# A change to a kernel

A Trainium2 kernel in raw Bass. Each change is traced through the code before it is run; then its result is given, and at the end why.

## The inputs

From the reference program:

~~~python
D_MODEL = 1024
BATCH = 1
SEQ = 1024
DEPTH = 1
DEC_BATCH = 1
DEC_SEQ = 64
PAST_LEN = 2048
CHUNK = 64
RET_HEADS = 4
RET_DK = 128
RET_DV = 128
RET_WIDTH = RET_HEADS * RET_DV
SB_HEADS = 8
SB_HEAD_DIM = 64
SB_WIDTH = SB_HEADS * SB_HEAD_DIM
MIX_WIDTH = RET_WIDTH + SB_WIDTH
IN_WIDTH = 2 * RET_HEADS * RET_DK + 2 * RET_WIDTH + 3 * SB_WIDTH
SB_BLOCK = 128
ROPE_BASE = 10000.0
N_GROUPS = 4
EXPERTS_PER_GROUP = 4
N_EXPERTS = N_GROUPS * EXPERTS_PER_GROUP
TOP_K_IN_GROUP = 2
D_EXPERT = 512
DEEPNORM_ALPHA = (2.0 * DEPTH) ** 0.25
DEEPNORM_BETA = (8.0 * DEPTH) ** -0.25
LN_EPS = 1e-5
kernel_name = 'hymba_retention_stickbreaking_hmoe_stream_step'
~~~

The reference program's inputs, by name, type and shape:

~~~text
x_prompt: float32 [1, 1024, 1024]
x_sample: float32 [1, 64, 1024]
cache_sb_k: float32 [1, 1, 8, 2048, 64]
cache_sb_v: float32 [1, 1, 8, 2048, 64]
state_ret: float32 [1, 1, 4, 128, 128]
c_prompt: float32 [1, 1024]
c_sample: float32 [1, 1024]
w_in: float32 [1, 1024, 3584]
w_out: float32 [1, 1024, 1024]
ret_norm_g: float32 [1, 512]
sb_norm_g: float32 [1, 512]
w_ada_mix: float32 [1, 1024, 3072]
b_ada_mix: float32 [1, 3072]
ln_mix_g: float32 [1, 1024]
ln_mix_b: float32 [1, 1024]
w_ada_ffn: float32 [1, 1024, 3072]
b_ada_ffn: float32 [1, 3072]
ln_ffn_g: float32 [1, 1024]
ln_ffn_b: float32 [1, 1024]
w_group: float32 [1, 1024, 4]
b_group: float32 [1, 4]
w_router: float32 [1, 1024, 16]
b_router: float32 [1, 16]
w_e_gate: float32 [1, 16, 1024, 512]
w_e_up: float32 [1, 16, 1024, 512]
w_e_down: float32 [1, 16, 512, 1024]
~~~

## The kernel

This version passes the check below. Parts that the changes do not touch are left out, as marked.

~~~python
from contextlib import ExitStack
import numpy as np
import concourse.bass as bass
from concourse import mybir
ALU = mybir.AluOpType
ACT = mybir.ActivationFunctionType
AX = mybir.AxisListType
F32 = mybir.dt.float32
F32R = mybir.dt.float32r
BF16 = mybir.dt.bfloat16
I32 = mybir.dt.int32
P = 128
D = 1024
KC = D // P
SEQ = 1024
DEC = 64
PAST = 2048
TILES = SEQ // P + 1
LAST = TILES - 1
TOK = SEQ + DEC
RET_HEADS = 4
SB_HEADS = 8
PAIRS = SB_HEADS // 2
HD = 64
EXPERTS = 16
F = 512
FC = F // P
ALPHA = 2.0 ** 0.25
EPS = 1e-5
NEG = -1.0e30
CHUNK_SCALE = HD ** -0.5
MAX_BLOCKS = 33
ARENA = 53104
SMALLS = 608 + 1552 + 2560
EXPERT_W = 2 * KC * F + FC * D
LOG_GAMMA = np.log1p(-np.exp2(-5.0 - np.arange(RET_HEADS)))
STEPS_BEFORE = [0, 9, 18, 27, 39, 48, 57, 66]
C_IDENT = 0
C_CAUSAL = 128
C_NEG = C_CAUSAL + 128
C_NEGS = C_NEG + 128
C_GQ = C_NEGS + 64
C_GK = C_GQ + 4
C_TRI = C_GK + 4
C_FIRST = C_TRI + 128
C_VALID = C_FIRST + 4
C_LIMIT = C_VALID + TILES
C_MAIN = C_LIMIT + 8
C_COS = C_MAIN
C_SIN = C_COS + TILES * 64
C_END = C_SIN + TILES * 128
# ... lines 52 to 75 left out
    def __init__(self, eng, sem):
        self.eng, self.sem, self.n = eng, sem, 0
    def __call__(self, ins):
        ins.then_inc(self.sem, 1)
        self.n += 1
        self.eng.wait_ge(self.sem, self.n)
def rows_of(t):
    return P if t < LAST else DEC
def attention_groups():
    groups = []
    for pair in range(PAIRS):
        for i in range(SEQ // P):
            hi = i + 1
            while hi > 0:
                lo = max(0, hi - 4)
                groups.append((pair, i, list(range(lo, hi)), hi == i + 1, lo == 0))
                hi = lo
        for lo, hi in ((13, 17), (9, 13), (5, 9), (1, 5), (0, 1)):
            groups.append((pair, LAST, list(range(lo, hi)), hi == 17, lo == 0))
    return groups
def stream_step(nc, a):
# ... lines 97 to 100 left out
    with ExitStack() as ctx:
        with nc.sbuf_tensor("smalls", [P, SMALLS], F32) as smalls, nc.sbuf_tensor("arena", [P, ARENA - SMALLS], F32) as arena:
            pass
        psum = [ctx.enter_context(nc.psum_tensor(f"psum{i}", [P, 2, 512], F32)) for i in range(4)]
        def bank(i):
            return psum[i // 2][:, i % 2, :]
        def sem(name):
            return ctx.enter_context(nc.semaphore(name))
        top = [0]
        def region(n):
            off = top[0]
            top[0] += n
            return off
        def view(off, *dims, dt=F32):
            n = int(np.prod(dims))
            v = smalls[:, off:off + n] if off < SMALLS else arena[:, off - SMALLS:off - SMALLS + n]
            if dt is not F32:
                v = v.bitcast(dt)
            names = "abcd"[:len(dims)]
            if len(dims) == 1:
                return v
            return v.rearrange(f"p ({' '.join(names)}) -> p {' '.join(names)}",
                               **{k: d for k, d in zip(names, dims)})
        r_const = region(608)
        r_small = region(1552)
        r_tmp = region(2560)
        r_a = region(8704)
        r_w = region(8192)
        r_m = region(9216)
        r_sq = region(4352)
        r_b = region(17920)
# ... lines 132 to 135 left out
        def named(places, dt):
            named_ctx = ExitStack()
            tensors, at = {}, 0
            for name, off, n in places:
                if off > at:
                    named_ctx.enter_context(nc.sbuf_tensor(f"before_{name}", [P, off - at], F32))
                tensors[name] = named_ctx.enter_context(nc.sbuf_tensor(name, [P, n], dt))
                at = off + n
            named_ctx.close()
            return tensors
        raw = named([("raw_odd", r_a, EXPERT_W), ("raw_even", r_m, EXPERT_W)], F32)
        split = named(split_places, F32R)
        projected_f = named([("hT", r_a, KC * TOK), ("win", r_w, 8192)], F32)
        projected_s = named([("x_low", r_a, KC * TOK), ("win_low", r_w, 8192), ("win_high", r_m, 9 * D),
                             ("x_high", r_b + 8960, KC * TOK)], F32R)
        cst = view(r_const, C_MAIN)
        rot = view(r_sq, C_END - C_MAIN)
        ident = cst[:, C_IDENT:C_IDENT + 128]
        small = [r_small]
        def tiny(*dims, dt=F32):
            off = small[0]
            small[0] += int(np.prod(dims))
            assert small[0] <= r_small + 1552
            return view(off, *dims, dt=dt)
# ... lines 160 to 191 left out
        tok_i = tiny(9, dt=I32)
        tile_i = tiny(9, dt=I32)
        xt = view(r_m, 9, D)
        mixed = view(r_m, 9, D)
        hT, x_low, x_high = [t[:].rearrange("p (k n) -> p k n", k=KC)
                             for t in (projected_f["hT"], projected_s["x_low"], projected_s["x_high"])]
        mixT = view(r_a, KC, TOK)
        ada_b = [view(r_b + 4096 * i, KC, 512) for i in range(4)]
        ada_m = [view(r_m + 4096 * i, KC, 512) for i in range(2)]
        ada_rows = view(r_sq + C_END - C_MAIN, 2048)
        bias_row = view(r_sq + C_END - C_MAIN, 2, 512)
        row_out = view(r_sq + C_END - C_MAIN + 1024, 2, 512)
        ada_acc = view(r_m + 8192, 2, 512)
        win, win_low = [[t[:, 4096 * i:4096 * i + 4096].rearrange("p (k n) -> p k n", k=KC) for i in range(2)]
                        for t in (projected_f["win"], projected_s["win_low"])]
        win_high = projected_s["win_high"][:].rearrange("p (k n) -> p k n", k=9)[:, 0:KC, 512:1024]
        wout = view(r_w, KC, D)
        qhT = view(r_b, 4, TOK)
        khT = view(r_b + 4352, 4, TOK)
        kh = view(r_b + 8704, 9, 4, 128)
        vr = view(r_b + 13312, 9, 4, 128)
        sqT = view(r_sq, 4, TOK)
        skT = view(r_b, 4, TOK)
        sv = view(r_b + 4352, 9, 512)
# ... lines 216 to 219 left out
        U = view(r_tmp, 2, 4, 128)
# ... lines 221 to 231 left out
        s_wout, s_state = sem("wout_in"), sem("state_in")
        s_dv, s_po = sem("dve_steps"), sem("pool_steps")
        s_pH, s_pL = sem("operand_high"), sem("operand_low")
# ... lines 235 to 253 left out
        s_qk, s_sig, s_scan, s_wm = [sem(n) for n in ("scores_ready", "sigmoids_ready", "scan_done", "weights_ready")]
        s_wt, s_wte, s_wtd = sem("attention_turned"), sem("turned_copied_by_act"), sem("turned_copied_by_dve")
        s_pv, s_ov = sem("values_summed"), sem("sb_out_copied")
        s_sbv, s_sbr = sem("sb_variance"), sem("sb_rstd")
        s_brow, s_x5 = sem("row_tables_in"), [sem(f"x_again_in{i}") for i in range(2)]
        s_op, s_ope, s_ve1, s_nm1, s_ve2, s_nm2 = [sem(n) for n in
            ("out_projected", "out_read", "ln_variance", "ln_shift", "ln0_variance", "ln0_shift")]
# ... lines 261 to 284 left out
        NG = len(groups)
        per_pair = NG // PAIRS
        pieces = ((0, 4, 3), (4, 8, 11), (8, 9, 16))
        def width(s):
            _, i, tl, _, _ = groups[s]
            return sum(64 if (i == LAST and t == 16) else 128 for t in tl)
        def heads(s):
            return 2 if groups[s][1] < LAST else 1
        def piece_cols(piece):
            t0, t1_, _ = pieces[piece]
            return slice(t0 * P, t0 * P + (t1_ - t0 - 1) * P + rows_of(t1_ - 1))
# ... lines 296 to 306 left out
        LATE = (PAIRS - 1, 2)
        scans = [sum(heads(v) for v in range(s + 1)) for s in range(NG)]
        ring_no, by_act, by_dve = {}, {}, {}
        last_in_bank = {}
        before, place = {}, {}
        def enter(entry, evict, banks=None):
            ring_no[entry] = len(ring_no) + 1
            if banks is None:
                banks = (min((4, 5), key=lambda b: ring_no.get(last_in_bank.get(b), 0)),)
            place[entry] = banks[0]
            before[entry] = [last_in_bank[b] for b in banks if b in last_in_bank]
            evict[entry] = len(evict) + 1
            for b in banks:
                last_in_bank[b] = entry
        for s in range(NG + 3):
            if 2 <= s < NG + 2:
                enter(("weights", s - 2), by_act, (4, 5) if heads(s - 2) * width(s - 2) > 512 else None)
            if s == NG:
                enter(("ret", 0), by_act, (7,))
            for name, table_at in (("cache", cache_at), ("sums", sums_at), ("scales", scales_at)):
                if s in table_at:
                    enter((name,) + table_at[s], by_dve)
        enter(("sums",) + LATE, by_dve)
        for t in range(1, TILES):
            enter(("ret", t), by_act, (7,))
            if t == 3:
                enter(("scales",) + LATE, by_dve)
        col_of = [0, 512, 1024, 2048, 1536, 2560, 3072]
        reader = ["D", "D", "A", "A", "D", "A", "A"]
        steps = []
        for g in range(7):
            if g == 3:
# ... lines 339 to 341 left out
        NS = len(steps)
# ... lines 343 to 345 left out
        for g, _, _ in steps:
# ... lines 347 to 352 left out
        split_no = {}
        def split_event(kind, i, c):
            split_no[kind, i, c] = len(split_no)
            events.append(("split", kind, i, c))
# ... lines 357 to 385 left out
                        events.append(("ret", ret_i))
                        if k + 1 < STEPS_BEFORE[4]:
                            ret_within.setdefault(k + 1, []).append(ret_i)
                        ret_i += 1
        N_TURN = turn_no
        assert N_TURN == 27
        def ada_src(j):
            w = w_ada_mix if j < 6 else w_ada_ffn
            return w[0, :, (j % 6) * 512:(j % 6 + 1) * 512].rearrange("(k p) n -> p k n", p=P)
        def ret_pos(i):
            return i // 4, i % 4
        def gamma_chunk(t, h):
            return float(np.exp(LOG_GAMMA[h] * rows_of(t)))
# ... lines 399 to 412 left out
        def weights(t, off=0):
            return [t[:, off:off + 4096].rearrange("p (k n) -> p k n", k=KC),
                    t[:, off + 4096:off + 8192].rearrange("p (k n) -> p k n", k=KC),
                    t[:, off + 8192:off + 12288].rearrange("p (k n) -> p k n", k=FC)]
        def chunk(w3, c):
            if c < 4:
                return w3[c // 2][:, c % 2 * 4:c % 2 * 4 + 4, :]
            return w3[2][:, 2 * (c - 4):2 * (c - 4) + 2, :]
# ... lines 421 to 437 left out
        def rtiny(*dims, dt=F32):
            off = rt[0]
            rt[0] += int(np.prod(dims))
            assert rt[0] <= r_tmp + 2560
            return view(off, *dims, dt=dt)
# ... lines 443 to 484 left out
        def turned_weights(s):
            b, n, H = place["weights", s], len(groups[s][2]) * P, heads(s)
            if H * width(s) > 512:
                return psum[2]
            return bank(b)[:, 0:H * n].rearrange("p (h q) -> p h q", h=H)
        def wait_copied(eng, entry):
            if entry in by_act:
                eng.wait_ge(s_wte, by_act[entry])
            else:
                eng.wait_ge(s_wtd, by_dve[entry])
        def norm_scalars(step, G, r, col):
            c = slice(col, col + 1)
            step(G.tensor_tensor(ln_rstd[0:r, c], ln_ve[0:r, c], mhalf[0:r, 0:1], ALU.pow))
            step(G.tensor_tensor(ln_nmr[0:r, c], ln_mv[0:r, col, 0:1], ln_rstd[0:r, c], ALU.mult))
            return G.tensor_scalar(ln_nmr[0:r, c], ln_nmr[0:r, c], -1.0, None, ALU.mult)
        block = ctx.enter_context(nc.Block())
        @block.sync
        def _(sp):
# ... lines 503 to 513 left out
            def load_win(g):
                if g >= 2:
                    sp.wait_ge(s_proj, STEPS_BEFORE[g - 1])
                sp.dma_start(win[g % 2], w_in[0, :, col_of[g]:col_of[g] + 512].rearrange("(k p) n -> p k n", p=P)
                             ).then_inc(s_win[g % 2], 16)
            def load_ada(j):
                if j < 6:
                    sp.wait_ge(s_lt, 24)
                    sp.wait_ge(s_adat, 4)
                else:
                    sp.wait_ge(s_acc, 2 * (j - 5))
                sp.dma_start(ada_m[j % 2], ada_src(j)).then_inc(s_adaM[j % 2], 16)
                if j >= 6:
                    sp.wait_ge(s_rowo, 2 * (j - 5))
                b = (b_ada_mix if j < 6 else b_ada_ffn)[0:1, (j % 6) * 512:(j % 6 + 1) * 512]
                sp.dma_start(bias_row[0:1, j % 2], b).then_inc(s_bias[j % 2], 16)
# ... lines 530 to 565 left out
            def load_cache(pair):
                if pair:
                    sp.wait_ge(s_wt, ring_no["cache", pair - 1, 3])
                for hh in range(2):
                    for q in range(4):
                        sp.dma_start(kc[:, q, :, hh, :], cache_k[0, 0, 2 * pair + hh, 512 * q:512 * q + 512].rearrange(
                            "(t p) d -> p t d", p=P)).then_inc(s_kc[0], 16)
                if pair:
                    sp.wait_ge(s_pv, per_pair * pair)
                for hh in range(2):
                    for q in range(4):
                        sp.dma_start(vc[:, q, :, hh, :], cache_v[0, 0, 2 * pair + hh, 512 * q:512 * q + 512].rearrange(
                            "(t p) d -> p t d", p=P)).then_inc(s_kc[1], 16)
            load_cache(0)
            sp.dma_start(wout, w_out[0].rearrange("(k p) n -> p k n", p=P)).then_inc(s_wout, 16)
            for pair in range(1, PAIRS):
                load_cache(pair)
            sp.wait_ge(s_pv, NG - 4)
            for i in range(2):
                sp.wait_ge(s_modw[i], 16 * 8)
            sp.wait_ge(s_vo, 16 * TILES)
            def mod_row(ada, s, part):
                return mod_rows[ada, s:s + 1, part * D:(part + 1) * D].to_broadcast([P, D])
            for slot, src in enumerate((mod_row(0, 0, 2), mod_row(0, 1, 2), mod_row(1, 0, 1), mod_row(1, 1, 1),
# ... lines 590 to 592 left out
                sp.dma_start(rows5[:, slot, :], src).then_inc(s_brow, 16)
            sp.wait_ge(s_pv, NG)
            def load_x(t):
                r = rows_of(t)
                if t >= 2:
                    sp.wait_ge(s_ve1, t - 1)
                src = x_prompt[0, t * P:t * P + r, :] if t < LAST else x_sample[0]
                sp.dma_start(xin[0:r, t % 2, :], src).then_inc(s_x5[t % 2], 16)
            def store_5(t):
                r = rows_of(t)
                sp.wait_ge(s_x1, t + 1)
                sp.dma_start(x1_dram[t * P:t * P + r, :], x1[0:r, t % 2, :]).then_inc(s_x1o[t % 2], 16)
                sp.wait_ge(s_h2, t + 1)
                sp.dma_start(h2_dram[t * P:t * P + r, :], h2[0:r, t % 2, :]).then_inc(s_h2o[t % 2], 16)
            load_x(0)
            load_x(1)
            def load_expert(e, k):
                for i, w in enumerate((w_e_gate, w_e_up, w_e_down)):
                    sp.dma_start(raw_w[k][i], w[0, e].rearrange("(k p) n -> p k n", p=P)).then_inc(s_e[k][i], 16)
            for t in range(TILES):
                if t + 2 < TILES:
                    load_x(t + 2)
                if t == 3:
                    sp.wait_ge(s_wt, ring_no["ret", LAST])
                    load_expert(0, 0)
                store_5(t)
            sp.wait_ge(s_op, TILES)
            load_expert(1, 1)
            sp.wait_ge(s_lg, 9)
            sp.wait_ge(s_x1o[0], 16 * 5)
            sp.wait_ge(s_h2o[0], 16 * 5)
            sp.wait_ge(s_x1o[1], 16 * 4)
            sp.wait_ge(s_h2o[1], 16 * 4)
# ... lines 626 to 659 left out
        def _(pe):
            pe_last = [None]
            def mm(*x, **y):
                pe_last[0] = nc.tensor.matmul(*x, **y)
                return pe_last[0]
# ... lines 665 to 696 left out
            def split_products(out, x_high, x_low, w_high, w_low, start, stop):
                mm(out, x_high, w_high, start=start, stop=False)
                mm(out, x_high, w_low, start=False, stop=False)
                return mm(out, x_low, w_high, start=False, stop=stop)
# ... lines 701 to 795 left out
            def qk(s):
                pair, i, tl, first, _ = groups[s]
                if s >= 2:
                    pe.wait_ge(s_sig, 2 * s - 2)
                z = psum[s % 2]
                w = width(s)
                if i < LAST:
                    for a_ in range(2):
                        mm(z[:, a_, 0:w], sqT[64 * a_:64 * a_ + 64, pair, i * P:(i + 1) * P],
                           skT[64 * a_:64 * a_ + 64, pair, tl[0] * P:tl[0] * P + w], start=True, stop=not first)
                    if first:
                        for a_ in range(2):
                            mm(z[:, a_, w - P:w], half_ident, half_neg, start=False, stop=True)
                else:
                    for hh in range(2):
                        q = sqT[64 * hh:64 * hh + 64, pair, SEQ:SEQ + DEC]
                        zz = z[64 * hh:64 * hh + 64, 0]
                        if first:
                            wait_copied(pe, ("cache", pair, 3))
                            mm(zz[:, 0:w - DEC], q, kTs[64 * hh:64 * hh + 64, tl[0] * P:PAST], start=True, stop=True)
                            mm(zz[:, w - DEC:w], q, skT[64 * hh:64 * hh + 64, pair, SEQ:SEQ + DEC],
                               start=False, stop=False, skip_group_check=True)
                        else:
                            mm(zz[:, 0:w], q, kTs[64 * hh:64 * hh + 64, tl[0] * P:tl[0] * P + w],
                               start=True, stop=True)
                    if first:
                        mm(z[:, 0, w - DEC:w], half_ident, half_negs, start=False, stop=True, skip_group_check=True)
                pe_last[0].then_inc(s_qk, 1)
            def bank_free(entry):
                for e in before[entry]:
                    wait_copied(pe, e)
            def weights_turn(s):
                _, i, tl, _, _ = groups[s]
                pe.wait_ge(s_wm, scans[s])
                bank_free(("weights", s))
                for a_ in range(heads(s)):
                    for j, t in enumerate(tl):
                        r = 64 if (i == LAST and t == 16) else P
                        last = nc.tensor.transpose(turned_weights(s)[0:r, a_, j * P:(j + 1) * P],
                                                   beta[:, s % 3, a_, j * P:j * P + r], ident)
                last.then_inc(s_wt, 1)
            def cache_turn(pair, n):
                pe.wait_ge(s_kc[0], 128 * (pair + 1))
                bank_free(("cache", pair, n))
                for j in range(4):
                    last = nc.tensor.transpose(bank(place["cache", pair, n])[:, j * P:(j + 1) * P],
                                               kc[:, n, j].rearrange("p h d -> p (h d)"), ident)
                last.then_inc(s_wt, 1)
            def ret_turn(t):
                r = rows_of(t)
                bank_free(("ret", t))
                for k in range(4):
                    last = nc.tensor.transpose(bank(7)[:, k * P:k * P + r], mixed[0:r, t, k * P:(k + 1) * P],
                                               ident[0:r, 0:r])
                last.then_inc(s_wt, 1)
            def head_sums(pair, piece):
                t0, t1_, _ = pieces[piece]
                pe.wait_ge(s_sq, 3 * pair + piece + 1)
                bank_free(("sums", pair, piece))
                for t in range(t0, t1_):
                    r = rows_of(t)
                    c0 = (t - t0) * P
                    last = mm(bank(place["sums", pair, piece])[0:r, 2 * (t - t0):2 * (t - t0) + 2], squares[:, c0:c0 + r], head_ones,
                              start=True, stop=True)
                last.then_inc(s_wt, 1)
            def head_scales(pair, piece):
                t0, t1_, _ = pieces[piece]
                pe.wait_ge(s_sbr, 3 * pair + piece + 1)
                bank_free(("scales", pair, piece))
                for t in range(t0, t1_):
                    r = rows_of(t)
                    c0 = (t - t0) * P
                    for a_ in range(2):
                        h = 2 * pair + a_
                        last = mm(bank(place["scales", pair, piece])[64 * a_:64 * a_ + 64, c0:c0 + r],
                                  sb_rstd[0:r, t, h:h + 1].to_broadcast([r, 64]), ident[0:r, 0:r], start=True, stop=True)
                last.then_inc(s_wt, 1)
            def values(s):
                pair, i, tl, first, last_group = groups[s]
# ... lines 875 to 881 left out
                for j, t in enumerate(tl):
                    st, sp_ = (first and j == 0), (last_group and j == len(tl) - 1)
                    for a_ in range(2):
# ... lines 885 to 891 left out
                        else:
                            last = mm(oa[:, 0:DEC], vc[:, t // 4, t % 4, a_, :], wT[:, s % 2, 0, j, 64 * a_:64 * a_ + 64],
                                      start=st, stop=sp_)
                last.then_inc(s_pv, 1)
            def out_part(t, hh, ks):
                r = rows_of(t)
                for k in ks:
                    last = mm(psum[t % 2][0:r, hh, :], mixT[:, k, t * P:t * P + r],
                              wout[:, k, hh * 512:(hh + 1) * 512], start=(k == 0), stop=(k == KC - 1))
                return last
            pe.wait_ge(s_mr, 9)
            qk(0)
            for s in range(NG + 3):
                if 2 <= s < NG + 2:
                    weights_turn(s - 2)
# ... lines 907 to 910 left out
                if s == NG:
                    pe.wait_ge(s_scan, scans[NG - 1])
                    ret_turn(0)
                if s in cache_at:
                    cache_turn(*cache_at[s])
                if s in sums_at:
                    head_sums(*sums_at[s])
                if s in scales_at:
                    head_scales(*scales_at[s])
                if s == NG + 1:
                    wait_copied(pe, ("ret", 0))
                    wait_copied(pe, ("scales", 2, 2))
                    pe.wait_ge(s_wout, 16)
                    out_part(0, 0, range(7))
            out_part(0, 1, range(7))
            head_sums(*LATE)
            def h2_turned(t):
                r = rows_of(t)
                pe.wait_ge(s_h2, t + 1)
                if t:
                    pe.wait_ge(s_hte, t)
                for k in range(KC):
                    last = nc.tensor.transpose(psum[2][:, k // 4, (k % 4) * P:(k % 4) * P + r],
                                               h2[0:r, t % 2, k * P:(k + 1) * P], ident[0:r, 0:r])
                last.then_inc(s_ht, 1)
            def logits(t):
                r = rows_of(t)
                pe.wait_ge(s_hte, t + 1)
                if t == 0:
                    pe.wait_ge(s_router, 64)
                for k in range(KC):
                    last = mm(bank(6)[0:r, t * 20:t * 20 + 20], h2T[:, k, 0:r], router_w[:, k, :],
                              start=(k == 0), stop=(k == KC - 1))
                last.then_inc(s_lg, 1)
            for t in range(TILES):
                if t >= 2:
                    pe.wait_ge(s_ope, t - 1)
                for piece, (t0, _, _) in enumerate(pieces):
                    if t == t0:
                        wait_copied(pe, ("scales", PAIRS - 1, piece))
                if t:
                    wait_copied(pe, ("ret", t))
                for hh in range(2):
                    if hh == 0 and 2 * t + 1 < TILES:
                        ret_turn(2 * t + 1)
                    last = out_part(t, hh, range(KC) if t else (7,))
                    if (t, hh) == (1, 0):
                        head_scales(*LATE)
                    if hh == 0 and 2 * t + 2 < TILES:
                        ret_turn(2 * t + 2)
                    if hh == 1:
                        last.then_inc(s_op, 1)
                    elif t >= 3:
                        logits(t - 3)
                if t == 2:
                    wait_copied(pe, ("scales",) + LATE)
                if t >= 2:
                    h2_turned(t - 2)
# ... lines 969 to 988 left out
            def block_turn(b):
                pe.wait_ge(s_hg, 16 * (b + 1))
                for k in range(KC):
                    last = nc.tensor.transpose(psum[1][:, k // 4, (k % 4) * P:(k % 4 + 1) * P],
                                               hg[:, k * P:(k + 1) * P], ident)
                last.then_inc(s_htr, 1)
# ... lines 995 to 1038 left out
        def _(act):
            A = nc.scalar.activation
# ... lines 1041 to 1055 left out
            def turned(n, g, t):
                r = rows_of(t)
                dst = (qhT, khT, None, None, None, skT)[g]
                act.wait_ge(s_tr, n + 1)
                b = bank(3 if n % 2 == 0 else 7)
                A(dst[:, :, t * P:t * P + r], b.rearrange("p (h c) -> p h c", h=4)[:, :, 0:r], ACT.Copy).then_inc(s_tre, 1)
            for ev in events:
                if ev[0] == "proj":
# ... lines 1064 to 1085 left out
                    elif g == 5:
                        if t == 0:
                            act.wait_ge(s_mr, 9)
                        if t >= 2:
                            act.wait_ge(s_ko[t % 2], 16 * (t // 2))
                            act.wait_ge(s_tr, 18 + t - 1)
                        A(nat[t % 2][0:r].rearrange("p h d -> p (h d)"), b[0:r], ACT.Copy).then_inc(s_freeA, 1)
                    elif g == 6:
                        A(sv[0:r, t], b[0:r], ACT.Copy).then_inc(s_freeA, 1)
                elif ev[0] == "split":
                    _, kind, i, c = ev
                    if kind == "x":
                        act.wait_ge(s_ro, 36)
                        rows = slice(i * P, i * P + rows_of(i))
                        A(x_high[:, :, rows], hT[:, :, rows], ACT.Copy).then_inc(s_pH, 1)
                    else:
                        if c == 0:
                            act.wait_ge(s_win[i % 2], 16 * (i // 2 + 1))
                            act.wait_ge(s_proj, STEPS_BEFORE[i])
                        A(win_high[:, c, :], win[i % 2][:, c, :], ACT.Copy).then_inc(s_pH, 1)
                elif ev[0] == "turn":
                    turned(*ev[1:])
# ... lines 1108 to 1113 left out
                elif ev[0] == "ret":
                    i = ev[1]
                    if i < 36:
# ... lines 1117 to 1120 left out
                        if i == 0:
                            act.wait_ge(s_rope, 18)
                            act.wait_ge(s_tr, 18)
                        A(kvs[:, i % 2], bank(6)[:, 0:128], ACT.Copy, scale=gamma_chunk(t, h)).then_inc(s_kvs, 1)
                    if i >= 1:
                        j = i - 1
# ... lines 1127 to 1129 left out
                        if j == 0:
                            act.wait_ge(s_rowo, 16)
                        A(mixed[0:r, t, h * P:(h + 1) * P], bank(5)[0:r, 0:128], ACT.Copy).then_inc(s_oev, 1)
            def copy_weights(s):
                _, i, tl, _, _ = groups[s]
                act.wait_ge(s_wt, ring_no["weights", s])
                if s >= 2:
                    act.wait_ge(s_pv, s - 1)
                H = heads(s)
                n_full = len(tl) - (i == LAST and tl[-1] == 16)
                src = turned_weights(s)
                last = A(wT[:, s % 2, 0:H, 0:n_full].rearrange("p h t q -> p h (t q)"), src[:, 0:H, 0:n_full * P], ACT.Copy)
                if n_full < len(tl):
                    last = A(wT[0:64, s % 2, 0, n_full], src[0:64, 0, n_full * P:n_full * P + P], ACT.Copy)
                last.then_inc(s_wte, 1)
            def copy_ret(t):
                r = rows_of(t)
                act.wait_ge(s_wt, ring_no["ret", t])
                for k in range(4):
                    last = A(mixT[:, k, t * P:t * P + r], bank(7)[:, k * P:k * P + r], ACT.Copy, scale=colv[:, 64 + k:65 + k])
                last.then_inc(s_wte, 1)
            def square(pair, piece):
                cols = piece_cols(piece)
                n = 3 * pair + piece
                act.wait_ge(s_ov, 9 * pair + pieces[piece][1])
                if n:
                    act.wait_ge(s_wt, ring_no[("sums",) + divmod(n - 1, 3)])
                A(squares[:, 0:cols.stop - cols.start], mixT[:, 4 + pair, cols], ACT.Square).then_inc(s_sq, 1)
            act.wait_ge(s_ko[0], 80)
            act.wait_ge(s_ko[1], 64)
            for s in range(NG + 4):
                if s < NG:
                    w, H = width(s), heads(s)
                    z = psum[s % 2][:, 0:H, 0:w]
                    act.wait_ge(s_qk, s + 1)
                    if s >= 3:
                        act.wait_ge(s_wm, scans[s - 3 + (not groups[s - 3][4])])
                    A(left[:, s % 3, 0:H, 512 - w:512], z, ACT.Sigmoid, scale=-CHUNK_SCALE).then_inc(s_sig, 1)
                    if s >= 3:
                        act.wait_ge(s_wt, ring_no["weights", s - 3])
                    A(beta[:, s % 3, 0:H, 0:w], z, ACT.Sigmoid, scale=CHUNK_SCALE).then_inc(s_sig, 1)
                if 2 <= s < NG + 2:
                    copy_weights(s - 2)
                if s == NG:
                    copy_ret(0)
                if s in squares_at:
                    square(*squares_at[s])
            square(*LATE)
            for t in range(TILES + 2):
                for v in (2 * t + 1, 2 * t + 2):
                    if v < TILES:
                        copy_ret(v)
                v = t - 1
                if 0 <= v < TILES:
                    r = rows_of(v)
                    act.wait_ge(s_nm2, v + 1)
                    if v >= 2:
                        act.wait_ge(s_h2o[v % 2], 16 * (v // 2))
# ... lines 1188 to 1191 left out
                if v >= 0:
                    r = rows_of(v)
                    act.wait_ge(s_ht, v + 1)
                    if v:
                        act.wait_ge(s_lg, v)
                    A(h2T[:, :, 0:r], psum[2].rearrange("p a (c q) -> p (a c) q", q=P)[:, :, 0:r], ACT.Copy).then_inc(s_hte, 1)
                if t < TILES:
                    r = rows_of(t)
# ... lines 1200 to 1206 left out
            def high_parts(k, cs, loads=None):
                for c in cs:
                    if loads is not None and c in (0, 2, 4):
                        act.wait_ge(s_e[k][c // 2], loads)
                    A(chunk(high_w, c), chunk(raw_w[k], c), ACT.Copy).then_inc(s_wH, 1)
            act.wait_ge(s_h2, TILES)
            high_parts(0, range(6), 16)
# ... lines 1214 to 1216 left out
            act.wait_ge(s_htr, 1)
            A(h_high.rearrange("p (a c) q -> p a (c q)", a=2), psum[1][:], ACT.Copy).then_inc(s_hH, 1)
            act.sem_inc(s_ye, 1)
            act.sem_inc(s_ys, 16)
            def act_pair(ee, final):
                for k in range(2):
# ... lines 1223 to 1226 left out
                    with act.Fori(first, end) as b:
# ... lines 1228 to 1232 left out
                        for half in range(2):
                            act.wait_ge(s_at, 2 * b + half + 1)
                            A(a_high[:, 2 * half:2 * half + 2], bank(6 + half)[:, 0:256].rearrange(
                                "p (f q) -> p f q", f=2), ACT.Copy).then_inc(s_aH, 1)
                        act.wait_ge(s_htr, b + 2)
                        A(h_high.rearrange("p (a c) q -> p a (c q)", a=2), psum[1][:], ACT.Copy).then_inc(s_hH, 1)
                        if follows:
                            with act.If(b + 1 == end):
# ... lines 1241 to 1263 left out
        def _(dve):
            V = nc.vector
            step = Steps(dve, s_dv)
            TT, TS, STT = V.tensor_tensor, V.tensor_scalar, V.scalar_tensor_tensor
            def done(ins, s, value):
                ins.then_inc(s, 1)
                dve.wait_ge(s, value)
# ... lines 1271 to 1284 left out
            def variance(src, r, dst):
                for hh in range(2):
                    step(V.bn_stats(stats[0:r, hh, :], src[:, hh * 512:(hh + 1) * 512]))
                step(V.bn_aggr(dst, stats[0:r].rearrange("p a b -> p (a b)")))
            def batch_ln(b, t0, t1_):
                dve.wait_ge(s_xb[b], 16)
                for t in range(t0, t1_):
                    variance(xt[0:rows_of(t), t, :], rows_of(t), mv[0:rows_of(t), t, :])
                r = rows_of(t0)
                done(TS(ve[0:r, t0:t1_], mv[0:r, t0:t1_, 1], EPS, None, ALU.add), s_ve, b + 1)
                dve.wait_ge(s_rstd, b + 1)
                step(STT(nmr[0:r, t0:t1_], mv[0:r, t0:t1_, 0], -1.0, rstd[0:r, t0:t1_], ALU.mult, ALU.mult))
                for t in range(t0, t1_):
                    x = xt[0:r, t, :]
                    done(TS(x, x, rstd[0:r, t:t + 1], nmr[0:r, t:t + 1], ALU.mult, ALU.add), s_xn, t + 1)
# ... lines 1300 to 1339 left out
            def head_stats(i):
                t, h = ret_pos(i)
                dve.wait_ge(s_oev, i + 1)
                r = rows_of(t)
                V.bn_stats(ret_stats[0:r, i, :], mixed[0:r, t, h * P:(h + 1) * P]).then_inc(s_dv, 1)
                step.n += 1
            for ev in events:
# ... lines 1347 to 1375 left out
                elif ev[0] == "split":
                    _, kind, i, c = ev
                    dve.wait_ge(s_pH, split_no[ev[1:]] + 1)
                    if kind == "x":
                        if i == 0:
                            dve.wait_ge(s_proj, STEPS_BEFORE[4])
                        rows = slice(i * P, i * P + rows_of(i))
                        TT(x_low[:, :, rows], hT[:, :, rows], x_high[:, :, rows].bitcast(F32), ALU.subtract).then_inc(s_pL, 1)
                    else:
                        TT(win_low[i % 2][:, c, :], win[i % 2][:, c, :], win_high[:, c, :].bitcast(F32),
                           ALU.subtract).then_inc(s_pL, 1)
                elif ev[0] == "adaout":
                    i = ev[1]
# ... lines 1389 to 1420 left out
                    dve.wait_ge(s_rrs, 1)
                    step(STT(ret_m, ret_m, -0.5, rstd_b, ALU.mult, ALU.mult))
            dve.wait_ge(s_mr, 9)
            dve.wait_ge(s_ro, 36)
            dve.wait_ge(s_proj, NS)
            step(V.tensor_copy(bank(7)[:, 0:1], ones_col))
            def take_sums(pair, piece):
                t0, t1_, _ = pieces[piece]
                r = rows_of(t0)
                dve.wait_ge(s_wt, ring_no["sums", pair, piece])
                TS(sb_sq[0:r, t0:t1_, 2 * pair:2 * pair + 2],
                   bank(place["sums", pair, piece])[0:r, 0:2 * (t1_ - t0)].rearrange("p (t h) -> p t h", h=2),
                   1.0 / 64, EPS, ALU.mult, ALU.add).then_inc(s_wtd, 1)
            def take_scales(pair, piece):
                cols = piece_cols(piece)
                dve.wait_ge(s_wt, ring_no["scales", pair, piece])
                o = mixT[:, 4 + pair, cols]
                STT(o, o, colv[:, 68 + pair:69 + pair], bank(place["scales", pair, piece])[:, 0:cols.stop - cols.start],
                    ALU.mult, ALU.mult).then_inc(s_wtd, 1)
            def take_values(s):
                pair, i, _, _, last_group = groups[s]
                if last_group:
                    o = 9 * pair + i
                    r = rows_of(i)
                    dve.wait_ge(s_pv, s + 1)
                    V.tensor_copy(mixT[:, 4 + pair, i * P:i * P + r], bank(6)[:, 0:r]).then_inc(s_ov, 1)
            for s in range(NG + 4):
                if s >= 4:
# ... lines 1449 to 1462 left out
                if s in cache_at:
                    pair, n = cache_at[s]
                    dve.wait_ge(s_wt, ring_no["cache", pair, n])
                    if (pair, n) == (0, 0):
                        dve.wait_ge(s_ko[0], 80)
                        dve.wait_ge(s_ko[1], 64)
                    V.tensor_copy(kTs[:, n * 512:(n + 1) * 512], bank(place["cache", pair, n])).then_inc(s_wtd, 1)
                if s in sums_at:
                    take_sums(*sums_at[s])
                if s in scales_at:
                    take_scales(*scales_at[s])
            take_sums(*LATE)
            take_scales(*LATE)
            def variance_out(x, r, col, s, value):
                variance(x, r, ln_mv[0:r, col, :])
                done(TS(ln_ve[0:r, col:col + 1], ln_mv[0:r, col, 1:2], EPS, None, ALU.add), s, value)
            dve.wait_ge(s_brow, 128)
            for t in range(TILES + 1):
                v = t - 1
                if v >= 0:
                    r = rows_of(v)
                    x = t1[0:r, v % 2]
                    dve.wait_ge(s_xh, v + 1)
                    step(TT(x, x, rows5[0:r, 6], ALU.mult))
                    if v >= 2:
                        dve.wait_ge(s_x1o[v % 2], 16 * (v // 2))
                        dve.wait_ge(s_h2a, v - 1)
                    done(TT(x1[0:r, v % 2], x, rows5[0:r, 7], ALU.add), s_x1, v + 1)
                    variance_out(x1[0:r, v % 2], r, 9 + v, s_ve2, v + 1)
                if t < TILES:
                    r = rows_of(t)
                    s = int(t == LAST)
                    x = t1[0:r, t % 2]
                    dve.wait_ge(s_op, t + 1)
                    done(TT(x, psum[t % 2][0:r].rearrange("p a b -> p (a b)"), rows5[0:r, s], ALU.mult), s_ope, t + 1)
                    dve.wait_ge(s_x5[t % 2], 16 * (t // 2 + 1))
# ... lines 1499 to 1513 left out
            def wide(v, n_=4):
                return v.unsqueeze(2).to_broadcast([P, 9, n_])
            def first_max(src, mx, dst):
                step(V.tensor_reduce(mx, src, AX.X, ALU.max))
                step(TT(eq, src, wide(mx), ALU.is_equal))
                step(TT(eq, eq, firsts, ALU.mult))
                step(V.tensor_reduce(eqm, eq, AX.X, ALU.max))
                step(TT(dst, eq, wide(eqm), ALU.is_equal))
# ... lines 1522 to 1578 left out
            def low_parts(k, cs, before):
                for c in cs:
                    dve.wait_ge(s_wH, before + c + 1)
                    TT(chunk(low_w[k], c), chunk(raw_w[k], c), chunk(high_w, c).bitcast(F32), ALU.subtract).then_inc(s_wL, 1)
# ... lines 1583 to 1636 left out
        def _(pool):
            G = nc.gpsimd
# ... lines 1639 to 1670 left out
            def sb_power(pair, piece):
                t0, t1_, _ = pieces[piece]
                r = rows_of(t0)
                pool.wait_ge(s_wtd, by_dve["sums", pair, piece])
                G.tensor_tensor(sb_rstd[0:r, t0:t1_, 2 * pair:2 * pair + 2], sb_sq[0:r, t0:t1_, 2 * pair:2 * pair + 2],
                                mhalf[0:r, 0:1].unsqueeze(2).to_broadcast([r, t1_ - t0, 2]), ALU.pow).then_inc(s_sbr, 1)
# ... lines 1677 to 1741 left out
            def gather(t):
                r = rows_of(t)
                for kk, dst in enumerate((ya[t], yc[t])):
                    pool.indirect_dma_start(dst[0:r], None, y_dram,
                                            bass.IndirectOffsetOnAxis(ap=slot_i[0:r, kk, t:t + 1], axis=0)).then_inc(s_y0[t % 4], 16)
# ... lines 1747 to 1760 left out
def launch_shapes():
    return [("y_prompt", (1, SEQ, D)), ("y_sample", (1, DEC, D)), ("k_prompt", (1, 1, SB_HEADS, SEQ, HD)),
            ("v_prompt", (1, 1, SB_HEADS, SEQ, HD)), ("state_prompt", (1, 1, RET_HEADS, 128, 128)),
            ("k_sample", (1, 1, SB_HEADS, DEC, HD)), ("v_sample", (1, 1, SB_HEADS, DEC, HD)),
            ("state_sample", (1, 1, RET_HEADS, 128, 128))]
_INS = ['x_prompt', 'x_sample', 'cache_sb_k', 'cache_sb_v', 'state_ret', 'c_prompt', 'c_sample', 'w_in', 'w_out',
        'ret_norm_g', 'sb_norm_g', 'w_ada_mix', 'b_ada_mix', 'ln_mix_g', 'ln_mix_b', 'w_ada_ffn', 'b_ada_ffn',
        'ln_ffn_g', 'ln_ffn_b', 'w_group', 'b_group', 'w_router', 'b_router', 'w_e_gate', 'w_e_up', 'w_e_down']
def kernel(**inputs):
# ... lines 1770 to 1773 left out
    for name in _INS:
        arr = np.ascontiguousarray(inputs[name])
        arrays[f"in_{name}"] = arr
        args.append(nc.dram_tensor(f"in_{name}", arr.shape, mybir.dt.from_np(arr.dtype), kind="ExternalInput").ap())
    arrays["in_consts"] = shape_constants()
    args.append(nc.dram_tensor("in_consts", (P, C_END), F32, kind="ExternalInput").ap())
    for name, shape in launch_shapes():
        args.append(nc.dram_tensor(f"out_{name}", shape, F32, kind="ExternalOutput").ap())
    for name, shape, dt in (("mod_rows", (2, 2, 3 * D), F32), ("x1_rows", (TOK, D), F32), ("h2_rows", (TOK, D), F32),
                            ("expert_rows", (MAX_BLOCKS * P, D), F32)):
        args.append(nc.dram_tensor(name, shape, dt, kind="Internal").ap())
# ... lines 1785 to 1788 left out
~~~

## The check

Each version is built for the chip and then run in the instruction-level simulator with its race detector on. The run must end, and the outputs must be finite and agree with the reference within bounds. A version can fail by a data race, a semaphore race, a deadlock, NaN or inf, wrong values, a read of memory that it has not written, or a refusal by the build. The simulator fills memory that was never written with NaN and refuses most reads of bytes that still belong to an earlier tile. The race detector takes semaphore waits and drains, with what follows from them, as order. Queue order serves between TensorE's matmuls and transposes, except in the row-tile case below; on another engine it does not order a compute instruction's write after an earlier compute instruction's read, whatever the distance. It also counts as data races, when nothing orders them, two engines on one PSUM bank and 32-partition quadrant, reads included; two matmuls from different row tiles of one tiling mode into one bank and quadrant; and two Pool instructions in which different Q7 cores both read or both write the same 16 partitions, the cores being counted from each operand's start partition. A wait on an engine's compute instruction covers its earlier compute instructions. Most reads of SBUF or PSUM bytes last written under another tensor's name are refused, padding included.

## Change 1, to the kernel above

~~~diff
--- before.py
+++ after.py
@@ -146,8 +146,8 @@
         raw = named([("raw_odd", r_a, EXPERT_W), ("raw_even", r_m, EXPERT_W)], F32)
         split = named(split_places, F32R)
         projected_f = named([("hT", r_a, KC * TOK), ("win", r_w, 8192)], F32)
-        projected_s = named([("x_low", r_a, KC * TOK), ("win_low", r_w, 8192), ("win_high", r_m, 9 * D),
-                             ("x_high", r_b + 8960, KC * TOK)], F32R)
+        projected_s = named([("mix_high", r_tmp, 2 * KC * P), ("x_low", r_a, KC * TOK), ("win_low", r_w, 8192),
+                             ("win_high", r_m, 9 * D), ("wout_high", r_sq, KC * 512), ("x_high", r_b + 8960, KC * TOK)], F32R)
         cst = view(r_const, C_MAIN)
         rot = view(r_sq, C_END - C_MAIN)
         ident = cst[:, C_IDENT:C_IDENT + 128]
@@ -206,6 +206,10 @@
                         for t in (projected_f["win"], projected_s["win_low"])]
         win_high = projected_s["win_high"][:].rearrange("p (k n) -> p k n", k=9)[:, 0:KC, 512:1024]
         wout = view(r_w, KC, D)
+        wout_f = projected_f["win"][:].rearrange("p (k n) -> p k n", k=KC)
+        wout_low = projected_s["win_low"][:].rearrange("p (k n) -> p k n", k=KC)
+        wout_high = [projected_s["wout_high"][:].rearrange("p (k n) -> p k n", k=KC), win_high]
+        mix_high = projected_s["mix_high"][:].rearrange("p (i k q) -> p i k q", i=2, k=KC)
         qhT = view(r_b, 4, TOK)
         khT = view(r_b + 4352, 4, TOK)
         kh = view(r_b + 8704, 9, 4, 128)
@@ -326,9 +330,10 @@
             for name, table_at in (("cache", cache_at), ("sums", sums_at), ("scales", scales_at)):
                 if s in table_at:
                     enter((name,) + table_at[s], by_dve)
-        enter(("sums",) + LATE, by_dve)
         for t in range(1, TILES):
             enter(("ret", t), by_act, (7,))
+            if t == 1:
+                enter(("sums",) + LATE, by_dve)
             if t == 3:
                 enter(("scales",) + LATE, by_dve)
         col_of = [0, 512, 1024, 2048, 1536, 2560, 3072]
@@ -389,6 +394,21 @@
                         ret_i += 1
         N_TURN = turn_no
         assert N_TURN == 27
+        out_split_no = {}
+        for hh in range(2):
+            for k in range(KC):
+                if (hh, k) == (0, 4):
+                    out_split_no["mixed", 0] = len(split_no) + len(out_split_no) + 1
+                out_split_no["wout", hh, k] = len(split_no) + len(out_split_no) + 1
+        for t in range(1, TILES):
+            out_split_no["mixed", t] = len(split_no) + len(out_split_no) + 1
+        first_splits = {NG: [("wout", 0, 0), ("wout", 0, 1), ("wout", 0, 2)],
+                        NG + 1: [("wout", 0, 3), ("mixed", 0), ("wout", 0, 4), ("wout", 0, 5)],
+                        NG + 2: [("wout", 0, 6), ("wout", 0, 7), ("wout", 1, 0)],
+                        NG + 3: [("wout", 1, 1), ("wout", 1, 2), ("wout", 1, 3)],
+                        NG + 4: [("wout", 1, 4), ("wout", 1, 5), ("wout", 1, 6), ("wout", 1, 7)]}
+        def tile_cols(t):
+            return slice(t * P, t * P + rows_of(t))
         def ada_src(j):
             w = w_ada_mix if j < 6 else w_ada_ffn
             return w[0, :, (j % 6) * 512:(j % 6 + 1) * 512].rearrange("(k p) n -> p k n", p=P)
@@ -612,11 +632,10 @@
             for t in range(TILES):
                 if t + 2 < TILES:
                     load_x(t + 2)
-                if t == 3:
-                    sp.wait_ge(s_wt, ring_no["ret", LAST])
+                if t == LAST:
+                    sp.wait_ge(s_op, TILES)
                     load_expert(0, 0)
                 store_5(t)
-            sp.wait_ge(s_op, TILES)
             load_expert(1, 1)
             sp.wait_ge(s_lg, 9)
             sp.wait_ge(s_x1o[0], 16 * 5)
@@ -895,9 +914,12 @@
                 last.then_inc(s_pv, 1)
             def out_part(t, hh, ks):
                 r = rows_of(t)
+                cols = slice(hh * 512, (hh + 1) * 512)
                 for k in ks:
-                    last = mm(psum[t % 2][0:r, hh, :], mixT[:, k, t * P:t * P + r],
-                              wout[:, k, hh * 512:(hh + 1) * 512], start=(k == 0), stop=(k == KC - 1))
+                    if t == 0:
+                        pe.wait_ge(s_pL, out_split_no["wout", hh, k])
+                    last = split_products(psum[t % 2][0:r, hh, :], mix_high[:, t % 2, k, 0:r], x_low[:, k, tile_cols(t)],
+                                          wout_high[hh][:, k, :], wout_low[:, k, cols], k == 0, k == KC - 1)
                 return last
             pe.wait_ge(s_mr, 9)
             qk(0)
@@ -917,13 +939,6 @@
                     head_sums(*sums_at[s])
                 if s in scales_at:
                     head_scales(*scales_at[s])
-                if s == NG + 1:
-                    wait_copied(pe, ("ret", 0))
-                    wait_copied(pe, ("scales", 2, 2))
-                    pe.wait_ge(s_wout, 16)
-                    out_part(0, 0, range(7))
-            out_part(0, 1, range(7))
-            head_sums(*LATE)
             def h2_turned(t):
                 r = rows_of(t)
                 pe.wait_ge(s_h2, t + 1)
@@ -945,15 +960,13 @@
             for t in range(TILES):
                 if t >= 2:
                     pe.wait_ge(s_ope, t - 1)
-                for piece, (t0, _, _) in enumerate(pieces):
-                    if t == t0:
-                        wait_copied(pe, ("scales", PAIRS - 1, piece))
-                if t:
-                    wait_copied(pe, ("ret", t))
+                pe.wait_ge(s_pL, out_split_no["mixed", t])
                 for hh in range(2):
                     if hh == 0 and 2 * t + 1 < TILES:
                         ret_turn(2 * t + 1)
-                    last = out_part(t, hh, range(KC) if t else (7,))
+                    last = out_part(t, hh, range(KC))
+                    if (t, hh) == (0, 0):
+                        head_sums(*LATE)
                     if (t, hh) == (1, 0):
                         head_scales(*LATE)
                     if hh == 0 and 2 * t + 2 < TILES:
@@ -1148,6 +1161,24 @@
                 for k in range(4):
                     last = A(mixT[:, k, t * P:t * P + r], bank(7)[:, k * P:k * P + r], ACT.Copy, scale=colv[:, 64 + k:65 + k])
                 last.then_inc(s_wte, 1)
+            def out_high(kind, *at):
+                if kind == "wout":
+                    hh, k = at
+                    if k == 0:
+                        act.wait_ge(s_wout, 16)
+                        act.wait_ge(s_pv if hh else s_qk, NG)
+                    A(wout_high[hh][:, k, :], wout_f[:, k, hh * 512:(hh + 1) * 512], ACT.Copy).then_inc(s_pH, 1)
+                else:
+                    t, = at
+                    if t >= 2:
+                        act.wait_ge(s_op, t - 1)
+                    else:
+                        act.wait_ge(s_qk, NG)
+                    act.wait_ge(s_wte, by_act["ret", t])
+                    for piece, (t0, t1_, _) in enumerate(pieces):
+                        if t0 <= t < t1_:
+                            wait_copied(act, ("scales", PAIRS - 1, piece))
+                    A(mix_high[:, t % 2, :, 0:rows_of(t)], hT[:, :, tile_cols(t)], ACT.Copy).then_inc(s_pH, 1)
             def square(pair, piece):
                 cols = piece_cols(piece)
                 n = 3 * pair + piece
@@ -1174,11 +1205,18 @@
                     copy_ret(0)
                 if s in squares_at:
                     square(*squares_at[s])
+                for split_ in first_splits.get(s, ()):
+                    out_high(*split_)
             square(*LATE)
+            for split_ in first_splits[NG + 4]:
+                out_high(*split_)
             for t in range(TILES + 2):
-                for v in (2 * t + 1, 2 * t + 2):
-                    if v < TILES:
-                        copy_ret(v)
+                if 2 * t + 1 < TILES:
+                    copy_ret(2 * t + 1)
+                if t + 1 < TILES:
+                    out_high("mixed", t + 1)
+                if 2 * t + 2 < TILES:
+                    copy_ret(2 * t + 2)
                 v = t - 1
                 if 0 <= v < TILES:
                     r = rows_of(v)
@@ -1424,6 +1462,16 @@
             dve.wait_ge(s_ro, 36)
             dve.wait_ge(s_proj, NS)
             step(V.tensor_copy(bank(7)[:, 0:1], ones_col))
+            def out_low(kind, *at):
+                dve.wait_ge(s_pH, out_split_no[(kind,) + at])
+                if kind == "wout":
+                    hh, k = at
+                    cols = slice(hh * 512, (hh + 1) * 512)
+                    TT(wout_low[:, k, cols], wout_f[:, k, cols], wout_high[hh][:, k, :].bitcast(F32), ALU.subtract).then_inc(s_pL, 1)
+                else:
+                    t, = at
+                    TT(x_low[:, :, tile_cols(t)], hT[:, :, tile_cols(t)],
+                       mix_high[:, t % 2, :, 0:rows_of(t)].bitcast(F32), ALU.subtract).then_inc(s_pL, 1)
             def take_sums(pair, piece):
                 t0, t1_, _ = pieces[piece]
                 r = rows_of(t0)
@@ -1471,6 +1519,10 @@
                     take_sums(*sums_at[s])
                 if s in scales_at:
                     take_scales(*scales_at[s])
+                for split_ in first_splits.get(s, ()):
+                    out_low(*split_)
+            for split_ in first_splits[NG + 4]:
+                out_low(*split_)
             take_sums(*LATE)
             take_scales(*LATE)
             def variance_out(x, r, col, s, value):
@@ -1478,6 +1530,8 @@
                 done(TS(ln_ve[0:r, col:col + 1], ln_mv[0:r, col, 1:2], EPS, None, ALU.add), s, value)
             dve.wait_ge(s_brow, 128)
             for t in range(TILES + 1):
+                if t + 1 < TILES:
+                    out_low("mixed", t + 1)
                 v = t - 1
                 if v >= 0:
                     r = rows_of(v)
~~~

### Trace

1. Hunks in order.
 - `projected_s` gains "mix_high" (r_tmp, 2048 words) and "wout_high" (r_sq, 4096 words), both F32R.
 - New names `wout_f` (tensor "win"), `wout_low` ("win_low"), `wout_high` ("wout_high" and `win_high`), `mix_high`.
 - The ring moves ("sums", LATE) to after ("ret", 1).
 - `out_split_no`, `first_splits` and `tile_cols` are added.
 - Sync: `load_expert(0, 0)` moves to t == LAST behind `s_op`.
 - PE: `out_part` becomes three products per k. The early out_part calls and several waits go, and `head_sums(*LATE)` moves into t = 0.
 - Act: `out_high`, with `s_pH`. DVE: `out_low`, with `s_pL`.

2. Space. The regions start at r_const 0, r_small 608, r_tmp 2160, r_a 4720, r_w 13424, r_m 21616, r_sq 30832, r_b 35184, and end at 53104. mix_high spans 2160 to 4208, wout_high 30832 to 34928, x_high 44144 to 52848. The places are listed in rising order, so `if off > at` pads correctly. No region grows. `win_high` takes words 512:1024 of the first 8 of the 9 1024-word rows in r_m, while the retention part of `mixed` uses words 0:512 of its rows, so those two do not meet. The views for beta, wT, kc and kTs are left out; their overlap with the new buffers cannot be checked and is not judged.

3. Operand legality. The Act copies go from SBUF fp32 to SBUF F32R, and the DVE subtracts from SBUF to SBUF with `.bitcast(F32)` on the high part. `split_products` receives F32R high and low parts, as in the projection. Each output is `psum[t % 2][0:r, hh, :]`, 512 fp32, one 2 KiB bank, which is the limit the Trainium skill's PSUM page gives for a matmul. The start flag falls on the first product of k = 0 only. This is legal.

4. Counts. Let S = len(split_no). wout (0,0..3) get S+1..S+4, mixed 0 gets S+5, wout (0,4..7) S+6..S+9, wout (1,0..7) S+10..S+17, mixed 1 S+18, mixed 8 S+25. The `first_splits` lists give 3 + 4 + 3 + 3 + 4 = 17 entries in that same order. Act increments `s_pH` and DVE increments `s_pL` in that order, so the numbers agree.

5. Who wrote what `out_high("wout", 0, 0)` reads, and under which name? The source is `wout_f[:, k, hh * 512:(hh + 1) * 512]`, with `wout_f = projected_f["win"][:]`, the tensor "win". The weights arrive by `sp.dma_start(wout, w_out[0]...)`, and `wout = view(r_w, KC, D)` is unchanged. Since r_w = 13424 is above SMALLS = 4720, `view` returns a slice of `arena`. So the 8192 words per partition of r_w were last written under the name "arena", and `act.wait_ge(s_wout, 16)` makes certain that this DMA is the latest writer. The Act read goes through "win". The check refuses most reads of bytes last written under another tensor's name. Equal addresses and correct values do not answer that rule.

6. Does a line between the two rewrite those bytes under "win"? `load_win` is the printed DMA writer of "win", for the seven projection groups; the projection finishes before attention, and `s_wout` orders the wout load before this read. No changed line redefines `wout` or adds a write through `wout_f`. The refusal is met when Act reaches s == NG.

7. The same question for mixed. `out_high("mixed", 0)` reads `hT[:, :, tile_cols(t)]`, tensor "hT". The retention half was written by `copy_ret` into `mixT[:, k, ...]`, and the other half by `take_values` and `take_scales` into `mixT[:, 4 + pair, ...]`, with `mixT = view(r_a, KC, TOK)`, again "arena". This is a second cross-name read of the same kind, at s == NG + 1. `out_low` repeats both reads on DVE.

8. The new low parts themselves. `wout_low` and `x_low` are written by DVE under "win_low" and "x_low" and read by PE under the same names. `wout_high` and `mix_high` are written by Act and read under their own names. These are consistent; only the sources are not.

9. Ring order. PE now issues ret 1, out_part(0, 0), sums LATE, ret 2, then at t = 1 ret 3, out_part(1, 0), scales LATE, ret 4. The ring enters ret 1, sums LATE, ret 2, ret 3, scales LATE, ret 4. The order of `s_wt` agrees.

10. Do the new waits close a cycle? DVE after the attention loop runs `out_low` for NG+4, then `take_sums(*LATE)`, then `take_scales(*LATE)`, whose line is `dve.wait_ge(s_wt, ring_no["scales", pair, piece])`. Only afterwards does the loop issue `out_low("mixed", 1)`. PE issues `head_scales(*LATE)` at (t, hh) == (1, 0), behind `pe.wait_ge(s_pL, out_split_no["mixed", t])` at t = 1, which needs S+18. At that point DVE has given S+17, and increment 18 is `out_low("mixed", 1)`. PE waits on DVE and DVE on PE; `s_wt` stops at ret 2, short of scales LATE. Before the change PE at t = 1 waited only for scales of piece 0 and ret 1, so this cycle is new and holds on every schedule that gets so far.

11. Remaining places. `mix_high` slot reuse is guarded by `act.wait_ge(s_op, t - 1)` for t >= 2: tile 2 waits for tile 0's matmuls, tile 8 for tile 6's. `load_expert(0, 0)` at t == LAST waits `s_op` 9, which does not depend on `store_5(8)`, so the move adds no cycle. The half hh = 1 of wout_high waits `s_pv` NG, and `copy_weights(NG - 1)` sits on Act at NG + 1, before that wait at NG + 2, so it closes.

12. Weighing. Two faults are certain from printed lines: the cross-name read of step 5 and the cycle of step 10. The read comes first in execution, at Act's step NG, while the cycle needs the last attention groups and output tile 0 to be over. The forecast is a refused read of memory whose bytes belong to another tensor; should that read be accepted, a hang would follow.

Verdict before the run: it reads memory that it has not written, or goes out of bounds (chance of passing: 3 in 100).

### Result

The version read memory that it had not written, or went out of bounds.

~~~text
RuntimeError: Attempt to read data for sbuf tensor win (id: 24) accessed memory that's potentially conflicting with
  - arena (line 102, 
~~~

## Trying a fix

Steps 5 and 7 found this fault: the message's reader is "win" (id 24), the owner of the bytes "arena", line 102; the message is cut after that. Both sources need arena names. Step 10's cycle stands behind it, so the late scales move after out_low("mixed", 1).

~~~diff
--- before.py
+++ after.py
@@ -207,5 +207,5 @@
         win_high = projected_s["win_high"][:].rearrange("p (k n) -> p k n", k=9)[:, 0:KC, 512:1024]
         wout = view(r_w, KC, D)
-        wout_f = projected_f["win"][:].rearrange("p (k n) -> p k n", k=KC)
+        wout_f = wout
         wout_low = projected_s["win_low"][:].rearrange("p (k n) -> p k n", k=KC)
         wout_high = [projected_s["wout_high"][:].rearrange("p (k n) -> p k n", k=KC), win_high]
@@ -1179,5 +1179,5 @@
                         if t0 <= t < t1_:
                             wait_copied(act, ("scales", PAIRS - 1, piece))
-                    A(mix_high[:, t % 2, :, 0:rows_of(t)], hT[:, :, tile_cols(t)], ACT.Copy).then_inc(s_pH, 1)
+                    A(mix_high[:, t % 2, :, 0:rows_of(t)], mixT[:, :, tile_cols(t)], ACT.Copy).then_inc(s_pH, 1)
             def square(pair, piece):
                 cols = piece_cols(piece)
@@ -1471,5 +1471,5 @@
                 else:
                     t, = at
-                    TT(x_low[:, :, tile_cols(t)], hT[:, :, tile_cols(t)],
+                    TT(x_low[:, :, tile_cols(t)], mixT[:, :, tile_cols(t)],
                        mix_high[:, t % 2, :, 0:rows_of(t)].bitcast(F32), ALU.subtract).then_inc(s_pL, 1)
             def take_sums(pair, piece):
@@ -1525,5 +1525,4 @@
                 out_low(*split_)
             take_sums(*LATE)
-            take_scales(*LATE)
             def variance_out(x, r, col, s, value):
                 variance(x, r, ln_mv[0:r, col, :])
@@ -1533,4 +1532,6 @@
                 if t + 1 < TILES:
                     out_low("mixed", t + 1)
+                if t == 0:
+                    take_scales(*LATE)
                 v = t - 1
                 if v >= 0:
~~~

wout and mixT name the same addresses and shapes under arena, their last writer. DVE now gives increment 18 of the low parts before it waits for the late scales, so PE can reach head_scales(*LATE); the order of s_wtd is unchanged, and tile 8 needs those scales only later. The remaining risk is an overlap of mix_high or wout_high with attention buffers on left-out lines, so a pass is somewhat more likely than not. Chance of passing: 64 in 100.

The patched version was refused by the build.

~~~text
DOES NOT COMPILE: (TensorTensor: I-7953)Source Kernel "kernel:"File "kernel.py",line 1470 [INTERNAL_ERROR] [NCC_IBIR228] State buffer allocation failed: total size of tensors that need to be allocated in state buffer to execute I-7953 exceeds state buffer per-partition capacity.
Total accessed bytes per partition: 242696
Tensor details:
arena: 193536 Bytes per Partition and total of: 24772608 Bytes in SB
wout_high: 16384 Bytes per Partition and total of: 2097152 Bytes in SB
win_low: 32768 Bytes per Partition and total of: 4194304 Bytes in SB
SB partition size: 229376
[cut]
~~~

### A second try, on top of the first

The run shows that the first patch fell short; the simulator never ran, so the cycle's repair is untested. The build adds the whole tensors one instruction names: arena 193536, wout_high 16384 and win_low 32768 bytes make 242688, the message's 242696 less 8, above 229376. Reading wout through arena in out_low set it off. The mixed subtraction has the same slip: 193536 for arena, 34816 for x_low and 8192 for mix_high make 236544. The repair has to join writer and reader under small names. So wout becomes a view of "win", which the DMA then writes, and mixT becomes hT, which copy_ret, take_values and take_scales then write. The two subtractions then name at most 102400 bytes. The message is cut after the SB partition size.

~~~diff
--- before.py
+++ after.py
@@ -196,5 +196,5 @@
         hT, x_low, x_high = [t[:].rearrange("p (k n) -> p k n", k=KC)
                              for t in (projected_f["hT"], projected_s["x_low"], projected_s["x_high"])]
-        mixT = view(r_a, KC, TOK)
+        mixT = hT
         ada_b = [view(r_b + 4096 * i, KC, 512) for i in range(4)]
         ada_m = [view(r_m + 4096 * i, KC, 512) for i in range(2)]
@@ -206,5 +206,5 @@
                         for t in (projected_f["win"], projected_s["win_low"])]
         win_high = projected_s["win_high"][:].rearrange("p (k n) -> p k n", k=9)[:, 0:KC, 512:1024]
-        wout = view(r_w, KC, D)
+        wout = projected_f["win"][:].rearrange("p (k n) -> p k n", k=KC)
         wout_f = wout
         wout_low = projected_s["win_low"][:].rearrange("p (k n) -> p k n", k=KC)
~~~

Every printed writer and reader of wout and mixT now uses win or hT, so both refusals should go. The square reads hT at 34816 bytes and may write arena, 228352 together, still below 229376. The moved late scales keep the cycle open. What remains is a left-out arena read of these bytes, or an overlap of mix_high or wout_high with attention buffers; neither can be excluded. Chance of passing: 72 in 100.

The patched version passed the check.

The pass confirms that consistent names under `win` and `hT` satisfy both the naming rule and the build; it was not run on a chip. It also bears out the move of `take_scales(*LATE)`, though no run tested that alone. Addresses and values stay the same. The late scales now also wait behind `s_brow`. Try 1's "Both sources need arena names" is false: for the naming rule, writers and readers had only to share a name.

## Why change 1 failed

The deciding rule is the stated check: most reads of bytes last written under another tensor's name are refused. In the passing kernel PE read `wout` and `mixT` under `arena`, the name that their writers had used.

The second refusal adds a build rule: the tensors that one instruction names are counted whole, even where their addresses overlap, and their sum has to fit a partition. Small named tensors on both sides meet both rules.

By the code, a chip would read the same fp32 bytes behind the same `s_wout` wait, so only the checker objects to the names. The version's separate semaphore cycle would likely hang a chip (not run): a wait placed ahead of the only increment that can release it never ends. Moving `take_scales(*LATE)` behind `out_low("mixed", 1)`, in DVE's t == 0, removes it.

The trace in hindsight. Step 5 decided it. Step 10 is false in "Before the change PE at t = 1 waited only for scales of piece 0 and ret 1": the scales wait fires only when t equals 0, 4 or 8, so at t = 1 PE waited for ret 1 and, through `bank_free` in `ret_turn(3)`, for ret 2 before its products; piece 0 was waited for at t = 0. The cycle of step 10 still holds by the code. No run showed it, because the first stopped earlier and both patched versions have the late scales moved behind `out_low("mixed", 1)`. Step 7's second cross-name read follows from the code but was not reached; the patched version lacks it. Step 2 rightly left the unseen buffer overlaps open.

To carry over. When a change adds a read through a new tensor over bytes that an older view fills, check that the last writer uses the same tensor name, and that the whole tensors one instruction names fit a partition together. Where it also adds a PE wait on DVE work, check that DVE issues that work before its own waits on later PE instructions.
